# A change to a kernel

A Trainium2 kernel in Tile. Each change is traced through the code before it is run; then its result is given, and at the end why.

## The inputs

From the reference program:

~~~python
D_MODEL = 1024
BATCH = 1
SEQ = 1024
DEPTH = 1
DEC_BATCH = 8
DEC_SEQ = 1
PAST_LEN = 8192
PAGE_SIZE = 128
SB_HEADS = 8
SB_HEAD_DIM = 64
SB_WIDTH = SB_HEADS * SB_HEAD_DIM
SB_BLOCK = 128
SB_BIAS_INIT = -8.0
GLA_HEADS = 4
GLA_HEAD_K = 64
GLA_HEAD_V = 128
GLA_K_WIDTH = GLA_HEADS * GLA_HEAD_K
GLA_V_WIDTH = GLA_HEADS * GLA_HEAD_V
GLA_GATE_RANK = 16
GLA_TAU = 16.0
GLA_CHUNK = 64
D_FF = 4 * D_MODEL
ALPHA = (2.0 * DEPTH) ** 0.25
BETA = (8.0 * DEPTH) ** -0.25
LN_EPS = 1e-5
GN_EPS = 1e-6
IN_SPLITS = (SB_WIDTH, SB_WIDTH, SB_WIDTH, GLA_K_WIDTH, GLA_K_WIDTH, GLA_V_WIDTH, GLA_V_WIDTH,
             GLA_GATE_RANK, D_MODEL, D_MODEL)
N_IN = 3 * SB_WIDTH + 2 * GLA_K_WIDTH + 2 * GLA_V_WIDTH + GLA_GATE_RANK + 2 * D_MODEL
kernel_name = "stickbreak_gla_deepnorm_adaln_step"
_first_inputs = setup_inputs
_narrow_inputs = setup_inputs
~~~

The reference program's inputs, by name, type and shape:

~~~text
x_prompt: float32 [1, 1024, 1024]
x_sample: float32 [8, 1, 1024]
cache_k: float32 [1, 640, 128, 8, 64]
cache_v: float32 [1, 640, 128, 8, 64]
state_gla: float32 [1, 8, 4, 64, 128]
page_table: int32 [8, 64]
c_prompt: float32 [1, 1024]
c_sample: float32 [8, 1024]
w_ada: float32 [1, 1024, 6144]
b_ada: float32 [1, 6144]
w_in: float32 [1, 1024, 5136]
sb_bias: float32 [1, 8]
w_gla_g2: float32 [1, 16, 256]
b_gla_g: float32 [1, 256]
gla_norm_g: float32 [1, 128]
w_up_a: float32 [1, 512, 1024]
w_up_b: float32 [1, 512, 1024]
w_o: float32 [1, 1024, 1024]
ln1_g: float32 [1, 1024]
ln1_b: float32 [1, 1024]
w_ff1: float32 [1, 1024, 4096]
w_ff2: float32 [1, 4096, 1024]
ln2_g: float32 [1, 1024]
ln2_b: float32 [1, 1024]
~~~

## The kernel

This version passes the check below. Parts that the changes do not touch are left out, as marked.

~~~python
import heapq
from contextlib import ExitStack
import numpy as np
import concourse.bass as bass
import concourse.tile as tile
from concourse import mybir
from concourse._compat import with_exitstack
F32 = mybir.dt.float32
F32R = mybir.dt.float32r
I32 = mybir.dt.int32
U8 = mybir.dt.uint8
AF = mybir.ActivationFunctionType
ALU = mybir.AluOpType
AX = mybir.AxisListType
PSUM = bass.MemoryType.PSUM
P = 128
# ... lines 17 to 21 left out
ALPHA = 2.0 ** 0.25
LN_EPS = 1e-5
GN_EPS = 1e-6
C_Q, C_K, C_V = 0, 512, 1024
# ... lines 26 to 34 stand in the diff
    def spawn(self, gen, lag=0.0):
        heapq.heappush(self.q, (self.t + lag, self.n, gen, None))
        self.n += 1
    def one(self):
        due, n, gen, cond = heapq.heappop(self.q)
        self.t = max(self.t, due)
        if cond is not None and not cond():
            heapq.heappush(self.q, (self.t + 0.5, n, gen, cond))
            return
        w = next(gen, "end")
        if w != "end":
            lag, cond = (0.0, w) if callable(w) else (w or 0.0, None)
            heapq.heappush(self.q, (self.t + lag, n, gen, cond))
    def due(self, budget=1.5):
        until = self.t + budget
        polled = 0
# ... lines 51 to 73 stand in the diff
            self.one()
@with_exitstack
def tile_trunk_step(ctx: ExitStack, tc: tile.TileContext, i: dict, o: dict):
    nc = tc.nc
    V, S, G, E = nc.vector, nc.scalar, nc.gpsimd, nc.tensor
    cp = ctx.enter_context(tc.tile_pool(name="cp", bufs=1))
    sb = ctx.enter_context(tc.tile_pool(name="sb", bufs=1))
    ps = ctx.enter_context(tc.tile_pool(name="ps", bufs=1, space=PSUM))
# ... lines 82 to 88 stand in the diff
        return sb.tile([P, 512], F32R, tag="b1", name=name, bufs=16)
    def b2(name):
        return sb.tile([P, 512], F32R, tag="b2", name=name, bufs=16)
    def small(shape, name, dt=F32):
        return sb.tile(list(shape), dt, tag="small", name=name, bufs=5)
    def lns(shape, name):
        return sb.tile(list(shape), F32, tag="lns", name=name, bufs=10)
    def raw(shape, name):
        return sb.tile(list(shape), F32, tag="raw", name=name, bufs=N_RAW)
    def kvt(shape, name):
        return sb.tile(list(shape), F32, tag="kv", name=name, bufs=N_KV)
    def dk(shape, name):
        return sb.tile(list(shape), F32, tag="dk", name=name, bufs=4)
    def p_mm(shape=(P, 512), name="pmm"):
        return ps.tile(list(shape), F32, tag="mm", name=name, bufs=2)
    def p_z(shape=(P, 512), name="pz"):
        return ps.tile(list(shape), F32, tag="z", name=name, bufs=2)
    def p_big(x, shape=(P, 512), name="pbig"):
        return (p_mm, p_z)[x % 2](shape, name)
    def p_tr(shape=(P, 512), name="ptr"):
        return ps.tile(list(shape), F32, tag="tr", name=name, bufs=2)
    flow = Flow()
    def mm(out, lhsT, rhs, start, stop, **kw):
        n = 1
        for x in out.shape[1:]:
            n *= x
        passes, m = (1, 128) if lhsT.dtype == F32R else (4, max(32, out.shape[0]))
        flow.t += max(0.03, n * passes / 2400.0 * (m / 128.0 if m < 128 else 1.0))
        return E.matmul(out, lhsT, rhs, start=start, stop=stop, **kw)
# ... lines 118 to 122 left out
    w_ada, w_in = i["w_ada"][0], i["w_in"][0]
    w_up = (i["w_up_a"][0], i["w_up_b"][0])
# ... lines 125 to 137 left out
    d_gv = [[tc.dram_tile([512, 256], F32, name=f"d_gv{n}{c}") for c in range(2)] for n in range(2)]
    d_o = [[[tc.dram_tile([P, 512], F32, name=f"d_o{x}{k}{n}") for n in range(2)] for k in range(4)] for x in range(2)]
# ... lines 140 to 144 left out
    ident = cp.tile([P, P], F32, name="ident")
    G.memset(ident, 0.0)
    G.affine_select(ident, ident, [[-1, P]], ALU.not_equal, 1.0, base=0, channel_multiplier=1)
    sel = cp.tile([P, 8], F32, name="sel")
# ... lines 149 to 173 left out
    gmask = cp.tile([P, 4, P], U8, name="gmask")
    V.tensor_copy(gmask, gm_f[:, None, :].to_broadcast([P, 4, P]))
    hm_f = hk([P, 512], "hm_f")
    V.memset(hm_f, 0.0)
    for q in range(4):
        V.tensor_copy(
            hm_f[32 * q : 32 * q + 8].rearrange("p (h d) -> p h d", d=64),
            ident[0:8, 0:8, None].to_broadcast([8, 8, 64]),
# ... lines 182 to 190 stand in the diff
    nc.scalar.dma_start(bias_b, i["sb_bias"][0].partition_broadcast(P))
    nbias_b = cp.tile([P, HS], F32, name="nbias_b")
    V.tensor_scalar(nbias_b, bias_b, -1.0, None, ALU.mult)
    bias_c = cp.tile([P, 2], F32, name="bias_c")
    for h in range(HS):
        nc.scalar.dma_start(bias_c[16 * h : 16 * h + 16, 0:1], i["sb_bias"][0, h : h + 1].partition_broadcast(16))
    V.tensor_scalar(bias_c[:, 1:2], bias_c[:, 0:1], -1.0, None, ALU.mult)
    gnorm = cp.tile([P, 1], F32, name="gnorm")
# ... lines 199 to 206 stand in the diff
            idx[32 * g : 32 * g + 32].rearrange("p (b j) -> p b j", b=NB),
            i["page_table"].rearrange("b (j a) -> a b j", a=4)[g].partition_broadcast(32),
        )
    pid = cp.tile([P, 1], I32, name="pid")
# ... lines 211 to 213 left out
    V.tensor_tensor(idx, idx, pid.to_broadcast([P, NB * 16]), ALU.add)
    def ln_stats(xs, n):
# ... lines 216 to 228 left out
    def split(src, hi, lo, eng=None):
        S.activation(hi, src, AF.Copy)
        (eng or G).tensor_tensor(lo, src, hi.bitcast(F32), ALU.subtract)
    def load_split(src_ap, a, b, name):
        r = raw([P, a, b], name)
        nc.sync.dma_start(r, src_ap)
        h = sb.tile([P, a, b], F32R, tag="whi", name=name + "h", bufs=N_W)
        lo = sb.tile([P, a, b], F32R, tag="wlo", name=name + "l", bufs=N_W)
        split(r, h, lo)
        return r, h, lo
    def w_cols(w, c0, n):
        return w[:, c0 : c0 + n].rearrange("(k p) c -> p k c", p=P)
# ... lines 241 to 250 left out
    done = set()
# ... lines 252 to 260 left out
    def ada(g):
        for j in range(4):
            c0 = 2048 * g + 512 * j
            nc.scalar.dma_start(ada_acc[32 * j : 32 * j + 32], i["b_ada"][0, c0 : c0 + 512].partition_broadcast(32))
        pa = p_mm(name="pa") if g == 0 else None
        for k in range(8):
            r = kvt([P, 2048], "ra")
            nc.sync.dma_start(r, w_ada[P * k : P * k + P, 2048 * g : 2048 * g + 2048])
            if g:
                yield ADA_LAG
                pa = p_tr(name="pa")
# ... lines 272 to 291 left out
        if g in (1, 2):
            j0 = 0 if g == 1 else 2
            for j in range(2):
                jj = j0 + j
# ... lines 296 to 303 stand in the diff
        for k in range(8):
            pt = p_tr([P, 4, P], "pT")
            for t in range(4):
                turn(pt[:, t, :], xts[t][k // 4][:, P * (k % 4) : P * (k % 4) + P], ident)
            evac(k, pt.rearrange("p a b -> p (a b)"))
    def sample_T(xs, scale, shift, dst):
        pt = p_tr([P, 8, 8], "psT")
        for k in range(8):
            turn(pt[:, k, :], xs[k // 4][0:8, P * (k % 4) : P * (k % 4) + P], ident[0:8, 0:8])
        t = small([P, 2, 4, 8], "tsT")
# ... lines 314 to 323 left out
            xw = sb.tile([P, D], F32, tag=("whi", "wlo")[t % 2], name="xw", bufs=N_W)
# ... lines 325 to 332 left out
    xst = raw([8, D], "xst")
    nc.scalar.dma_start(xst, x_s)
    xsn = [hk([8, 512], f"xsn{h}") for h in range(2)]
    normed(xsn, (xst[:, 0:512], xst[:, 512:1024]), 8)
    for _ in ada0:
        pass
    sample_T(xsn, ada_smp("sc1"), ada_smp("sh1"), hsT)
    for n in range(2):
        for k in range(8):
            t = xnT[n][k]
# ... lines 343 to 350 stand in the diff
        for k in range(8):
            mm(p[:m], w[0][:, k, c], hhi[k][n], start=k == 0, stop=False)
            mm(p[:m], w[1][:, k, c], hhi[k][n], start=False, stop=False)
            mm(p[:m], w[0][:, k, c], hlo[k][n], start=False, stop=k == 7)
            if k % 2 and k < 7:
                yield
        return p[:m]
    def smp(r, n, slot, nat=None):
        pp = p_tr([P, P], "psm")
        for kk in range(2):
            for j in range(4):
                k = 4 * kk + j
                mm(pp[32 * j : 32 * j + 32, :n], hsT[:, k, :], r[:, k, :n], start=kk == 0, stop=kk == 1)
        part = small([P, P], "part")
        S.activation(part[:, :n], pp[:, :n], AF.Copy)
        def rest():
            if slot is not None:
                p2 = p_tr([P, 8], "ps2")
                mm(p2[:n, 0:8], part[:, :n], sel, start=True, stop=True)
                S.activation(sT[:n, slot, :], p2[:n, 0:8], AF.Copy)
                done.add(("sT", slot))
            if nat is not None:
                p3 = p_tr([8, P], "ps3")
                mm(p3[:, :n], sel, part[:, :n], start=True, stop=True)
                nat(p3[:, :n])
            yield 0.0
        flow.spawn(rest(), SLAG)
    def nat_proj(c0, out, scr, nat, slot=None):
        def sums(part, cc):
            p3 = p_tr([8, 256], "ps3n")
            mm(p3, sel, part, start=True, stop=True)
            V.tensor_copy(nat[:, 256 * cc : 256 * cc + 256], p3)
            if slot is not None:
                p2 = p_tr([P, 2, 8], "pgv")
                for c in range(2):
                    mm(p2[:, c, :], part[:, P * c : P * c + P], sel, start=True, stop=True)
                V.tensor_copy(sT[:, slot + 2 * cc : slot + 2 * cc + 2, :], p2)
            done.add(("nats", c0, cc))
            yield 0.0
        for cc in range(2):
            c1 = c0 + 256 * cc
            ws = []
            pn = p_tr([P, 256], "pns")
            for kk in range(2):
                r, h, lo = load_split(
                    w_in[512 * kk : 512 * kk + 512, c1 : c1 + 256].rearrange("(k p) c -> p k c", p=P), 4, 256, "wn"
                )
                for k in range(4):
                    mm(pn[32 * k : 32 * k + 32], hsT[:, 4 * kk + k, :], r[:, k, :], start=kk == 0, stop=kk == 1)
                ws.append((h, lo))
            part = hk([P, 256], "partn")
            S.activation(part, pn, AF.Copy)
            flow.spawn(sums(part, cc), SLAG)
            for t in range(8):
                n, c = t // 4, slice(P * (t % 4), P * (t % 4) + P)
                p = p_big(t, [P, 256])
                for k in range(8):
                    h, lo = ws[k // 4]
                    mm(p, hhi[k][n][:, c], h[:, k % 4, :], start=k == 0, stop=False)
                    mm(p, hhi[k][n][:, c], lo[:, k % 4, :], start=False, stop=False)
                    mm(p, hlo[k][n][:, c], h[:, k % 4, :], start=False, stop=k == 7)
                    if k == 3:
                        yield
                vt = hk([P, 256], "vnat")
                S.activation(vt, p, AF.Copy)
                if out is not None:
                    nc.scalar.dma_start(out[P * t : P * t + P, 256 * cc : 256 * cc + 256], vt)
                nc.scalar.dma_start(scr[n][cc][P * (t % 4) : P * (t % 4) + P, :], vt)
                yield
            done.add(("nat", c0, cc))
    for c in range(4):
        r = raw([P, 8, P], "wq")
        nc.sync.dma_start(r, w_cols(w_in, C_Q + P * c, P))
        def to_q(p, c=c):
            S.activation(q_nat[:, P * c : P * c + P], p, AF.Copy)
            done.add(("q", c))
        smp(r, P, None, to_q)
    osT = cp.tile([P, 4, 32], F32, name="osT")
    V.memset(osT, 0.0)
    def gather(src, b, j, name):
        t = kvt([P, 2048], name)
        G.indirect_dma_start(t, None, src, bass.IndirectOffsetOnAxis(ap=idx[:, 16 * b + j : 16 * b + j + 1], axis=0))
        return t
# ... lines 434 to 452 stand in the diff
        for r in range(4):
            turn(pt[:, r, :], z[:, r].rearrange("p h j -> p (h j)"), ident)
        sg = dk([P, 512], "sgd")
        kp = dk([P, 513], "kpd")
        V.memset(kp[:, 512:513], 1.0)
        for dst, bcol, sc in ((sg, 0, 0.125), (kp, 1, -0.125)):
            S.activation(
                dst[:, 0:512].rearrange("c (p r) -> c r p", r=4), pt, AF.Sigmoid,
                bias=bias_c[:, bcol : bcol + 1], scale=sc,
            )
        V.tensor_tensor_scan(
            kp[:, 0:512][:, ::-1], kp[:, 0:512][:, ::-1], zcol.to_broadcast([P, 512]), 1.0, ALU.mult, ALU.max
        )
        yield 7.0
# ... lines 467 to 480 stand in the diff
        yield 6.0
        wT = dk([P, 4, 16, 8], "wT")
        pt = p_tr([P, 4, P], "pwT")
        for r in range(4):
            turn(pt[:, r, :], sg.rearrange("c (p r) -> c r p", r=4)[:, r, :], ident)
        S.activation(wT.rearrange("p r j h -> p r h j"), pt.rearrange("p r (h j) -> p r h j", h=8), AF.Copy)
        done.add(("kp", b))
        flow.spawn(v_task(b, wT), 1.0)
    def v_task(b, wT):
# ... lines 490 to 512 left out
        po = p_tr([P, 4], "posT")
# ... lines 514 to 520 left out
        rg = slice(64 * h2, 64 * h2 + 64)
# ... lines 522 to 524 left out
        for s0 in range(512 * ((n - 1) // 512), -1, -512):
# ... lines 526 to 546 left out
        ws = {}
        for nm, c0 in (("q", C_Q), ("k", C_K)):
# ... lines 549 to 594 left out
    def attn_back(hp, t, h2, ats, vp, ob, need):
        for ent in ats.values():
            sg, _, w = ent
# ... lines 598 to 606 left out
        po = p_z([P, P], "po")
        rg = slice(64 * h2, 64 * h2 + 64)
# ... lines 609 to 617 left out
    def log_sig(dst, x, b, tmp):
        S.activation(tmp, x, AF.Abs, bias=b)
        S.activation(tmp, tmp, AF.Exp, scale=-1.0)
        S.activation(tmp, tmp, AF.Ln, bias=1.0)
        V.tensor_scalar(dst, x, b, 0.0, ALU.add, ALU.min)
        V.tensor_tensor(dst, dst, tmp, ALU.subtract)
    def rms_gate(o_ap, gate, dst, n):
        sq = hk([P, 512], "sq")
        S.activation(sq[:, :n], o_ap, AF.Square)
        yield 3.0
        pm = p_tr()
        mm(pm[:, :n], ones, sq[:, :n], start=True, stop=True)
        S.activation(sq[:, :n], pm[:, :n], AF.Sqrt, bias=eps_gn, scale=1.0 / P)
# ... lines 631 to 644 stand in the diff
        hl = small([P, 8, 16], "wglh", F32R)
# ... lines 646 to 698 stand in the diff
            V.tensor_tensor_scan(b[:, cs], ones[:, 0:64], tmp[:, cs], 0.0, ALU.mult, ALU.add)
        ki, ke, eb = (fa([P, 512], x) for x in ("ki", "ke", "eb"))
        S.activation(eb, b, AF.Exp, scale=1.0 / 16)
        S.activation(ki, b, AF.Exp, scale=-1.0 / 16)
        b3 = b.rearrange("p (c x) -> p c x", x=64)
        V.tensor_tensor(
# ... lines 705 to 714 stand in the diff
            turn(pt[:, t, :], ke[:, P * t : P * t + P], ident)
        S.activation(ken, pt, AF.Copy)
        gv = [mid([P, 2, 256], f"gv{x}") for x in range(2)]
        for x in range(2):
            nc.sync.dma_start(gv[x], d_gv[n][hp][256 * x : 256 * x + 256, :].rearrange("(t p) c -> p t c", p=P))
        sa = [hk([P, 4, P], f"sa{x}") for x in range(2)]
        V.tensor_copy(sa[0][:, 0, :], s_car[hp])
        yield 4.0
        for half in range(2):
            pu = p_tr([P, 4, P], "pu")
            for cc in range(4):
# ... lines 726 to 733 left out
                V.scalar_tensor_tensor(
                    nxt, sa[c // 4][:, c % 4, :], eb[:, 64 * c + 63 : 64 * c + 64], pu[:, cc, :], ALU.mult, ALU.add
                )
            yield 2.0
        if n == 1:
            nc.scalar.dma_start(ns_p[2 * hp : 2 * hp + 2].rearrange("h k v -> (h k) v"), s_car[hp])
        yield 2.0
        for h2 in range(2):
            rg = slice(64 * h2, 64 * h2 + 64)
            pa = p_tr([P, 4, P], "patt")
# ... lines 744 to 759 stand in the diff
                    ci = 2 * t + x
                    mm(
# ... lines 762 to 778 stand in the diff
                    s0[hp][x], st0[4 * x : 4 * x + 4, 2 * hp : 2 * hp + 2].rearrange("b h k v -> (h k) b v")
                )
        gs = hk([P, 512], "gs")
# ... lines 782 to 785 left out
        ot = gs[:, 160:192].rearrange("p (a c b) -> p a c b", a=2, b=8)
        sr = gs[:, 192:224].rearrange("p (h b) -> p h b", b=8)
# ... lines 788 to 794 stand in the diff
        S.activation(inv, la, AF.Exp, scale=-1.0 / 16)
        V.scalar_tensor_tensor(qd, qT, 0.125, dec_, ALU.mult, ALU.mult)
        V.tensor_tensor(inv, inv, kT2, ALU.mult)
        V.tensor_tensor(inv, inv, qd, ALU.mult)
        for dst, src in ((qm, qd), (am, inv)):
            V.memset(dst, 0.0)
            for h2 in range(2):
                rg = slice(64 * h2, 64 * h2 + 64)
                V.tensor_copy(dst[rg, :, :, h2], src[rg])
        yield 5.0
        pa = p_tr([P, 32], "patts")
        mm(pa, ones, am.rearrange("p a b c -> p (a b c)"), start=True, stop=True)
        pi = p_z([P, 32], "pinter")
        for hp in range(2):
            for b in range(8):
                mm(pi[:, 16 * hp + 2 * b : 16 * hp + 2 * b + 2], s0[hp][b // 4][:, b % 4, :], qm[:, hp, b, :], start=True, stop=True)
        gvT = sT[:, SL_GV : SL_GV + 4, :].rearrange("p (a c) b -> p a c b", a=2)
        V.tensor_tensor(ot, pa.rearrange("p (a b c) -> p a c b", a=2, b=8), gvT, ALU.mult)
        V.tensor_tensor(ot, pi.rearrange("p (a b c) -> p a c b", a=2, b=8), ot, ALU.add)
        grT = sT[:, SL_GR : SL_GR + 4, :]
        S.activation(sr, grT, AF.Sigmoid)
        V.tensor_tensor(sr, sr, grT, ALU.mult)
# ... lines 817 to 822 stand in the diff
                pv = p_tr([P, P], "pvb")
                for h2 in range(2):
                    h = 2 * hp + h2
                    mm(
                        pv[64 * h2 : 64 * h2 + 64], ident[32:40, 32 + b : 33 + b].to_broadcast([8, 64]),
                        gv_nat[:, P * h : P * h + P], start=True, stop=True,
                    )
                V.tensor_scalar(s0[hp][b // 4][:, b % 4, :], s0[hp][b // 4][:, b % 4, :], dec_[:, hp, b : b + 1], None, ALU.mult)
                V.scalar_tensor_tensor(
                    s0[hp][b // 4][:, b % 4, :], pv, kT2[:, hp, b : b + 1], s0[hp][b // 4][:, b % 4, :], ALU.mult, ALU.add
                )
                yield 1.5
            for x in range(2):
                nc.scalar.dma_start(
                    ns_s[4 * x : 4 * x + 4, 2 * hp : 2 * hp + 2].rearrange("b h k v -> (h k) b v"), s0[hp][x]
# ... lines 838 to 857 stand in the diff
            t = alloc([P, 512], "row")
            nc.sync.dma_start(t, vec[512 * h : 512 * h + 512].partition_broadcast(P))
            out.append(t)
        return out
    def sub_ln(xs, n, g_t, b_t):
        normed(xs, xs, n)
        for h in range(2):
            G.tensor_tensor(xs[h][:n], xs[h][:n], g_t[h][:n], ALU.mult)
            G.tensor_tensor(xs[h][:n], xs[h][:n], b_t[h][:n], ALU.add)
    def halves(dram, n, name, alloc=hk):
        out = []
        for h in range(2):
            t = alloc([n, 512], name)
            nc.sync.dma_start(t, dram[:, 512 * h : 512 * h + 512])
            out.append(t)
        return out
    def sample_rows(*drams):
        t = kvt([8, 4, 512], "srow")
        for x, dram in enumerate(drams):
            nc.sync.dma_start(t[:, 2 * x : 2 * x + 2, :], dram.rearrange("b (h c) -> b h c", h=2))
        return [[t[:, 2 * x + h, :] for h in range(2)] for x in range(2)]
    def store(dram, xs, n):
        for h in range(2):
            nc.scalar.dma_start(dram[:, 512 * h : 512 * h + 512], xs[h][:n])
# ... lines 882 to 888 stand in the diff
                r = hk([P, 512], "or")
                nc.sync.dma_start(r, d_o[x][k][n])
# ... lines 891 to 913 stand in the diff
                acc.append(g)
                yield
            V.tensor_tensor(acc[0], acc[0], acc[1], ALU.add)
            h, lo = b2("mh"), b2("ml")
            split(acc[0], h, lo)
            mh.append((h, lo))
    def wo_tiles(cc):
        ws = []
        for kk in range(2):
            ws.append(load_split(
                w_o[512 * kk : 512 * kk + 512, 256 * cc : 256 * cc + 256].rearrange("(k p) c -> p k c", p=P),
                4, 256, "wo",
            ))
# ... lines 927 to 932 stand in the diff
            cs = slice(256 * (cc % 2), 256 * (cc % 2) + 256)
            hf = cc // 2
            ws = wo_tiles(cc)
            for t in range(4):
                c = slice(P * t, P * t + P)
                p = p_big(t, [P, 256])
                for k in range(8):
                    _, h, lo = ws[k // 4]
                    mm(p, mh[k][0][:, c], h[:, k % 4, :], start=k == 0, stop=False)
                    mm(p, mh[k][0][:, c], lo[:, k % 4, :], start=False, stop=False)
# ... lines 943 to 945 left out
                tmp = hk([P, 256], "tmp")
                V.tensor_tensor(tmp, gt_t[hf][:, cs], p, ALU.mult)
                V.scalar_tensor_tensor(xr[t][hf][:, cs], xr[t][hf][:, cs], ALPHA, tmp, ALU.mult, ALU.add)
# ... lines 949 to 952 left out
                    store(d_xn[4 * n + t], xr[t], P)
# ... lines 954 to 999 stand in the diff
        normed(xs, xs, 8)
        yield 12.0
        sample_T(xs, ada_smp("sc2"), ada_smp("sh2"), h2s)
        done.add("h2s")
    def second_in(n, h2, alloc):
        for hf in range(2):
            xs = []
            for t in range(4):
                x = hk([P, 512], "x1")
                nc.sync.dma_start(x, d_xn[4 * n + t][:, 512 * hf : 512 * hf + 512])
                xs.append(x)
            yield 9.0
            for kk in range(4):
# ... lines 1013 to 1020 left out
                h, lo = alloc("h2h"), alloc("h2l")
# ... lines 1022 to 1025 left out
    def ffn(n, h2, smpl):
# ... lines 1027 to 1032 left out
        def up_smp(u, part):
            p2 = p_tr([P, 8], "pfs2")
# ... lines 1035 to 1119 left out
        for t in range(4):
            xs = halves(d_x1[4 * n + t], P, "xf")
# ... lines 1122 to 1124 left out
        ws = yield from load_down(us)
        if smpl:
            part = hk([P, 512], "partf2")
            S.activation(part, pfs, AF.Copy)
            xs, gts = sample_rows(d_x1s, d_gate[1][1:9])
            yield 3.0
            for cc in range(2):
                p3 = p_tr([8, 512], "pfs3")
# ... lines 1133 to 1139 left out
        for t in range(4):
            tt = 512 * n + P * t
            for cc in range(2):
                p = down_tile(us, ws, t, cc)
                tmp = hk([P, 512], "tmpf")
                V.tensor_tensor(tmp, gt_t[cc], p, ALU.mult)
                V.tensor_tensor(f[t][cc], f[t][cc], tmp, ALU.add)
# ... lines 1147 to 1149 left out
            for h in range(2):
                S.activation(f[t][h], f[t][h], AF.Identity, bias=nm, scale=rs)
                G.tensor_tensor(f[t][h], f[t][h], g_t[h], ALU.mult)
# ... lines 1153 to 1175 stand in the diff
        yield from mix_up(1, mhb)
        flow.spawn(second_in(0, h2a, b1))
        yield from mix_out(1, mhb)
# ... lines 1179 to 1197 stand in the diff
    "ln1_g", "ln1_b", "w_ff1", "w_ff2", "ln2_g", "ln2_b",
]
# ... lines 1200 to 1227 left out
~~~

## The check

Each version is built for the chip and then run in the instruction-level simulator with its race detector on. The run must end, and the outputs must be finite and agree with the reference within bounds. A version can fail by a data race, a semaphore race, a deadlock, NaN or inf, wrong values, a read of memory that it has not written, or a refusal by the build. The simulator fills memory that was never written with NaN and refuses most reads of bytes that still belong to an earlier tile. Tile gives a tile its slot at its first write; tiles of one tag take their slots in the order in which the code first writes them, while other ready work may be reordered; a deadlock over slots is found when the kernel is built.

## Change 1, to the kernel above

~~~diff
--- before.py
+++ after.py
@@ -26,9 +26,9 @@
 C_GQ, C_GK, C_GV, C_GR, C_GL = 1536, 1792, 2048, 2560, 3072
 C_BA, C_BB = 3088, 4112
 ADA_LAG, SLAG = 16.0, 3.0
-K_PACE, V_LAG = 8.5, 9.0
+K_PACE, K_LAG, V_LAG = 8.5, 4.0, 9.0
 A_LAG, A_PACE, B_LAG, SG_MAX = 8.0, 2.0, 3.0, 5
-N_HK, N_RAW, N_W, N_KV = 9, 3, 3, 3
+N_HK, N_MID, N_RAW, N_W, N_KV = 8, 10, 3, 3, 3
 class Flow:
     def __init__(self):
         self.t, self.q, self.n = 0.0, [], 0
@@ -51,23 +51,35 @@
         while self.q and self.q[0][0] <= min(self.t, until) and polled < 40:
             polled += 1
             self.one()
-    def until(self, cond, fill):
-        idle, end = 0, None
-        if not callable(cond):
-            end = self.t + cond
-        while (self.t < end) if end is not None else (not cond()):
-            if next(fill, "end") != "end":
-                self.due()
-            elif end is not None and (not self.q or self.q[0][0] >= end):
-                self.t = end
+    def run(self, streams):
+        wait = [None] * len(streams)
+        idle = 0
+        def ready(x):
+            w = wait[x]
+            return w is None or (w() if callable(w) else self.t >= w)
+        while streams:
+            for x in range(len(streams)):
+                if ready(x):
+                    break
             else:
+                times = [w for w in wait if w is not None and not callable(w)]
+                if times and (not self.q or self.q[0][0] > min(times)):
+                    self.t = max(self.t, min(times))
+                    continue
                 idle += 1
                 assert self.q and idle < 100000, "nothing left that could go on"
                 self.one()
-    def run(self, heavy, fill=iter(())):
-        for w in heavy:
-            if w is not None:
-                self.until(w, fill)
+                continue
+            idle = 0
+            wait[x] = None
+            w = next(streams[x], "end")
+            while w is None:
+                self.due()
+                w = next(streams[x], "end")
+            if w == "end":
+                del streams[x], wait[x]
+            else:
+                wait[x] = w if callable(w) else self.t + w
             self.due()
     def drain(self):
         while self.q:
@@ -82,7 +94,7 @@
     def hk(shape, name, dt=F32):
         return sb.tile(list(shape), dt, tag="hk", name=name, bufs=N_HK)
     def mid(shape, name, dt=F32):
-        return sb.tile(list(shape), dt, tag="mid", name=name, bufs=8)
+        return sb.tile(list(shape), dt, tag="mid", name=name, bufs=N_MID)
     def fa(shape, name, dt=F32):
         return sb.tile(list(shape), dt, tag="fa", name=name, bufs=8)
     def b1(name):
@@ -182,9 +194,11 @@
         )
     hmask = cp.tile([P, 512], U8, name="hmask")
     V.tensor_copy(hmask, hm_f)
-    seg0 = cp.tile([1, 8, 16], F32, name="seg0")
+    nat = cp.tile([P, 512], F32, name="nat")
+    q_nat, gv_nat, v_nat = nat[0:8], nat[32:40], nat[64:72]
+    seg0, seg1 = (nat[96:97, P * x : P * x + P].rearrange("o (h j) -> o h j", h=8) for x in range(2))
+    crow = nat[96:97, 256:384]
     V.memset(seg0, 0.0)
-    seg1 = cp.tile([1, 8, 16], F32, name="seg1")
     V.memset(seg1, 0.0)
     V.memset(seg1[:, :, 15:16], 1.0)
     bias_b = cp.tile([P, HS], F32, name="bias_b")
@@ -199,8 +213,9 @@
     nc.scalar.dma_start(gnorm, i["gla_norm_g"].rearrange("o (p u) -> (o p) u", u=1))
     bgla = cp.tile([P, 2], F32, name="bgla")
     nc.scalar.dma_start(bgla, i["b_gla_g"].rearrange("o (c p) -> (o p) c", p=P))
-    wg2 = cp.tile([16, 256], F32, name="wg2")
-    nc.scalar.dma_start(wg2, i["w_gla_g2"][0])
+    wg2 = cp.tile([P, 256], F32, name="wg2")
+    for q in range(4):
+        nc.scalar.dma_start(wg2[32 * q : 32 * q + 16], i["w_gla_g2"][0])
     idx = cp.tile([P, NB * 16], I32, name="idx")
     for g in range(4):
         G.dma_start(
@@ -296,8 +311,8 @@
                 nc.scalar.dma_start(d_gate[g - 1][:, 512 * j : 512 * j + 512], adn[32 * jj : 32 * jj + 9])
         done.add(f"ada{g}")
         yield 0.0
-    hhi = [[b1(f"hhi{k}_{n}") for n in range(2)] for k in range(8)]
-    hlo = [[b2(f"hlo{k}_{n}") for n in range(2)] for k in range(8)]
+    hhi = [[(b1, b2)[n](f"hhi{k}_{n}") for n in range(2)] for k in range(8)]
+    hlo = [[(b1, b2)[n](f"hlo{k}_{n}") for n in range(2)] for k in range(8)]
     hsT = cp.tile([P, 8, 32], F32, name="hsT")
     V.memset(hsT, 0.0)
     def transposed(xts, evac):
@@ -343,8 +358,6 @@
             V.tensor_scalar(t, t, ada_col("sc1", k), ada_col("sh1", k), ALU.mult, ALU.add)
             split(t, hhi[k][n], hlo[k][n], V if n == 0 or k % 2 else G)
     sT = cp.tile([P, 41, 8], F32, name="sT")
-    nat = cp.tile([P, 512], F32, name="nat")
-    q_nat, gv_nat, v_nat = nat[0:8], nat[32:40], nat[64:72]
     def proj_T(w, c, n):
         p = p_mm()
         m = c.stop - c.start
@@ -434,19 +447,23 @@
     def k_task():
         yield lambda: all(("q", c) in done for c in range(4))
         for b in range(NB):
-            if b > 1:
-                yield lambda: ("kp", b - 2) in done
+            if b:
+                yield lambda: ("kd", b - 1) in done and (b == 1 or ("kp", b - 2) in done)
             z = dk([P, 4, 8, 16], "z")
             qb = ps.tile([P, 512], F32, tag="qb", name="qb", bufs=1)
             mm(qb, ident[0:8, b : b + 1].to_broadcast([8, P]), q_nat, start=True, stop=True)
             for j in range(16):
                 kt = gather(ck, b, j, "kt")
-                k3 = kt.rearrange("p (r c) -> p r c", c=512)
-                V.tensor_tensor(k3, k3, qb[:, None, :].to_broadcast([P, 4, 512]), ALU.mult)
-                V.tensor_reduce(z[:, :, :, j], kt.rearrange("p (r h d) -> p r h d", r=4, h=8), AX.X, ALU.add)
+                flow.spawn(k_dot(j, z, qb, kt), K_LAG)
                 yield K_PACE if b else 0.6 * K_PACE
-            flow.spawn(k_post(b, z), 8.0)
+            flow.spawn(k_post(b, z), K_LAG + 6.0)
+    def k_dot(j, z, qb, kt):
+        k3 = kt.rearrange("p (r c) -> p r c", c=512)
+        V.tensor_tensor(k3, k3, qb[:, None, :].to_broadcast([P, 4, 512]), ALU.mult)
+        V.tensor_reduce(z[:, :, :, j], kt.rearrange("p (r h d) -> p r h d", r=4, h=8), AX.X, ALU.add)
+        yield 0.0
     def k_post(b, z):
+        done.add(("kd", b))
         if b > 1:
             yield lambda: ("v", b - 2) in done
         pt = p_tr([P, 4, P], "pzT")
@@ -467,14 +484,13 @@
         pr = p_tr([1, 8, 16], "prow")
         mm(pr.rearrange("o h j -> o (h j)"), kp[:, 0:1], ident, start=True, stop=True)
         V.tensor_copy(seg0[:, :, 0:15], pr[:, :, 1:16])
-        row = sb.tile([1, P], F32, tag="row", name="crow", bufs=1)
         V.tensor_tensor_scan(
-            row[:, ::-1], seg0.rearrange("o h j -> o (h j)")[:, ::-1],
+            crow[:, ::-1], seg0.rearrange("o h j -> o (h j)")[:, ::-1],
             seg1.rearrange("o h j -> o (h j)")[:, ::-1], 1.0, ALU.mult, ALU.max,
         )
         yield 5.0
         pc = p_tr([P, 1], "pcol")
-        mm(pc, row, ident[0:1, 0:1], start=True, stop=True)
+        mm(pc, crow, ident[96:97, 96:97], start=True, stop=True)
         col = sb.tile([P, 1], F32, tag="col", name="ccol", bufs=2)
         S.activation(col, pc, AF.Copy)
         V.scalar_tensor_tensor(sg, sg, col, kp[:, 1:513], ALU.mult, ALU.mult)
@@ -631,14 +647,13 @@
         V.reciprocal(sq[:, :n], sq[:, :n])
         V.tensor_tensor(sq[:, :n], sq[:, :n], o_ap, ALU.mult)
         V.scalar_tensor_tensor(dst, sq[:, :n], gnorm, gate, ALU.mult, ALU.mult)
-    gmt = [cp.tile([P, 4, P], F32, name=f"gmt{x}") for x in range(2)]
-    for x in range(2):
-        V.memset(gmt[x], 0.0)
+    gmt = cp.tile([P, 4, P], F32, name="gmt")
+    V.memset(gmt, 0.0)
     ogs = cp.tile([P, 4, 32], F32, name="ogs")
     V.memset(ogs, 0.0)
     SL_GQ, SL_GK, SL_GV, SL_GR, SL_GL, SL_BA, SL_BB = 12, 14, 16, 20, 24, 25, 33
     s_car = [cp.tile([P, P], F32, name=f"s_car{hp}") for hp in range(2)]
-    glive = [0, 0]
+    glT = cp.tile([P, 256], F32, name="glT")
     def gla():
         rl = small([P, 8, 16], "wgl")
         nc.sync.dma_start(rl, w_cols(w_in, C_GL, 16))
@@ -646,53 +661,55 @@
         ll = small([P, 8, 16], "wgll", F32R)
         split(rl, hl, ll)
         smp(rl, 16, SL_GL)
-        glT = []
         for n in range(2):
             p = yield from proj_T((hl, ll), slice(0, 16), n)
-            g = mid([16, 512], f"glT{n}")
-            S.activation(g, p, AF.Copy)
-            glT.append(g)
+            for x in range(2):
+                q = 2 * n + x
+                S.activation(glT[32 * q : 32 * q + 16], p[:, 256 * x : 256 * x + 256], AF.Copy)
             yield
         for hp in range(2):
-            dcy = [None, None]
-            for n in range(2):
-                flow.spawn(gla_decay(hp, n, glT, dcy), 3.0)
-            srs = []
-            if hp:
-                yield lambda: ("core", 0, 1) in done
-            for h2 in range(2):
-                wr = load_split(w_cols(w_in, C_GR + P * (2 * hp + h2), P), 8, P, "wgr")
-                smp(wr[0], P, SL_GR + 2 * hp + h2)
-                for n in range(2):
+            V.memset(s_car[hp], 0.0)
+        before = None
+        for n in range(2):
+            for hp in range(2):
+                if before is not None:
+                    yield lambda before=before: ("core",) + before in done
+                before = (hp, n)
+                dcy = []
+                flow.spawn(gla_decay(hp, n, dcy), 3.0)
+                srs = []
+                for h2 in range(2):
+                    wr = load_split(w_cols(w_in, C_GR + P * (2 * hp + h2), P), 8, P, "wgr")
+                    if n == 0:
+                        smp(wr[0], P, SL_GR + 2 * hp + h2)
                     p = yield from proj_T(wr[1:], slice(0, P), n)
                     sr = mid([P, 512], f"sr{n}")
                     S.activation(sr, p, AF.Sigmoid)
                     V.tensor_tensor(sr, sr, p, ALU.mult)
                     srs.append(sr)
                     yield
-            yield lambda: None not in dcy
-            wq = load_split(w_cols(w_in, C_GQ + P * hp, P), 8, P, "wgq")
-            smp(wq[0], P, SL_GQ + hp)
-            wk = load_split(w_cols(w_in, C_GK + P * hp, P), 8, P, "wgk")
-            smp(wk[0], P, SL_GK + hp)
-            V.memset(s_car[hp], 0.0)
-            for n in range(2):
-                ki, ke, eb = dcy[n]
+                wq = load_split(w_cols(w_in, C_GQ + P * hp, P), 8, P, "wgq")
+                if n == 0:
+                    smp(wq[0], P, SL_GQ + hp)
+                yield lambda: len(dcy) > 0
+                ki, ke, eb = dcy
                 qd = fa([P, 512], "qd")
                 p = yield from proj_T(wq[1:], slice(0, P), n)
                 V.scalar_tensor_tensor(qd, p, 0.125, eb, ALU.mult, ALU.mult)
                 yield
+                wk = load_split(w_cols(w_in, C_GK + P * hp, P), 8, P, "wgk")
+                if n == 0:
+                    smp(wk[0], P, SL_GK + hp)
                 p = yield from proj_T(wk[1:], slice(0, P), n)
                 V.tensor_tensor(ki, ki, p, ALU.mult)
                 V.tensor_tensor(ke, ke, p, ALU.mult)
-                yield
                 flow.spawn(gla_core(hp, n, qd, ki, ke, eb, srs), 4.0)
-    def gla_decay(hp, n, glT, dcy):
-        yield lambda: glive[0] < 2
-        glive[0] += 1
+    def gla_decay(hp, n, dcy):
         b, tmp = hk([P, 512], "b"), hk([P, 512], "gtmp")
         p = p_tr()
-        mm(p, wg2[:, P * hp : P * hp + P], glT[n], start=True, stop=True)
+        for x in range(2):
+            q = slice(32 * (2 * n + x), 32 * (2 * n + x) + 16)
+            mm(p[:, 256 * x : 256 * x + 256], wg2[q, P * hp : P * hp + P], glT[q], start=True, stop=True)
         log_sig(tmp, p, bgla[:, hp : hp + 1], b)
         for c in range(8):
             cs = slice(64 * c, 64 * c + 64)
@@ -705,10 +722,9 @@
             ke.rearrange("p (c x) -> p c x", x=64), b3[:, :, 63:64].to_broadcast([P, 8, 64]), b3, ALU.subtract
         )
         S.activation(ke, ke, AF.Exp, scale=1.0 / 16)
-        dcy[n] = (ki, ke, eb)
+        dcy += [ki, ke, eb]
+        yield 0.0
     def gla_core(hp, n, qd, ki, ke, eb, srs):
-        yield lambda: glive[1] == 0
-        glive[1] = 1
         ken = hk([P, 4, P], "ken")
         pt = p_tr([P, 4, P], "pke")
         for t in range(4):
@@ -744,16 +760,13 @@
             for t in range(4):
                 c = slice(P * t, P * t + P)
                 mm(pa[:, t, :], ki[rg, c], qd[rg, c], start=True, stop=True)
-            V.copy_predicated(gmt[h2], gmask, pa)
-            yield 1.5
-        yield 3.0
-        for h2 in range(2):
-            rg = slice(64 * h2, 64 * h2 + 64)
+            V.copy_predicated(gmt, gmask, pa)
+            yield 4.0
             po = p_z([P, 512], "pgo")
             for t in range(4):
                 oc = po[:, P * t : P * t + P]
                 mm(
-                    oc, gv[t // 2][:, t % 2, P * h2 : P * h2 + P], gmt[h2][:, t, :], start=t == 0, stop=False,
+                    oc, gv[t // 2][:, t % 2, P * h2 : P * h2 + P], gmt[:, t, :], start=t == 0, stop=False,
                     skip_group_check=True,
                 )
                 for x in range(2):
@@ -762,17 +775,20 @@
                         oc[:, 64 * x : 64 * x + 64], sa[ci // 4][rg, ci % 4, :], qd[rg, 64 * ci : 64 * ci + 64],
                         start=False, stop=t == 3 and x == 1, skip_group_check=True,
                     )
-            og = hk([P, 512], "og")
-            if h2:
-                glive[1] = 0
-            yield from rms_gate(po, srs[2 * h2 + n], og, 512)
-            nc.scalar.dma_start(d_o[1][2 * hp + h2][n], og)
-            yield 1.0
-        glive[0] -= 1
-        done.add(("core", hp, n))
+            flow.spawn(gla_out(hp, n, h2, po, srs[h2]), 3.0)
+            yield 3.0
+    def gla_out(hp, n, h2, po, sr):
+        og = hk([P, 512], "og")
+        yield from rms_gate(po, sr, og, 512)
+        nc.scalar.dma_start(d_o[1][2 * hp + h2][n], og)
+        if h2:
+            done.add(("core", hp, n))
     def gla_sample():
+        yield lambda: all(("sT", x) in done for x in range(SL_GQ, SL_BA) if not SL_GV <= x < SL_GV + 4)
+        yield lambda: all(("nats", C_GV, x) in done for x in range(2))
         qT, kT2 = sT[:, SL_GQ : SL_GQ + 2, :], sT[:, SL_GK : SL_GK + 2, :]
-        s0 = [[dk([P, 4, P], f"s0_{hp}{x}") for x in range(2)] for hp in range(2)]
+        s0t = kvt([P, 2, 2, 4, P], "s0")
+        s0 = [[s0t[:, hp, x] for x in range(2)] for hp in range(2)]
         for hp in range(2):
             for x in range(2):
                 nc.sync.dma_start(
@@ -788,7 +804,7 @@
         og = gs[:, 224:256]
         for hp in range(2):
             p = p_tr([P, 8], "plas")
-            mm(p, wg2[:, P * hp : P * hp + P], sT[0:16, SL_GL, :], start=True, stop=True)
+            mm(p, wg2[0:16, P * hp : P * hp + P], sT[0:16, SL_GL, :], start=True, stop=True)
             log_sig(la[:, hp], p, bgla[:, hp : hp + 1], tm[:, hp])
         yield 6.0
         S.activation(dec_, la, AF.Exp, scale=1.0 / 16)
@@ -817,6 +833,7 @@
         yield 2.0
         yield from rms_gate(ot.rearrange("p a c b -> p (a c b)"), sr.rearrange("p h b -> p (h b)"), og, 32)
         V.tensor_copy(ogs[:, :, 0:8], og.rearrange("p (h b) -> p h b", b=8))
+        done.add("ogs")
         yield 3.0
         for hp in range(2):
             for b in range(8):
@@ -838,20 +855,27 @@
                 )
             yield 3.0
     def branch_gates():
-        for x, (c0, slot) in enumerate(((C_BA, SL_BA), (C_BB, SL_BB))):
-            for m in range(8):
-                w = load_split(w_cols(w_in, c0 + P * m, P), 8, P, "wbr")
-                smp(w[0], P, slot + m)
-                for n in range(2):
-                    p = yield from proj_T(w[1:], slice(0, P), n)
+        blocks = [(x, m) for x in range(2) for m in range(8)]
+        while blocks:
+            some = blocks[: 3 if len(blocks) == 3 else 1]
+            del blocks[: len(some)]
+            ws = []
+            for n in range(2):
+                for y, (x, m) in enumerate(some):
+                    if n == 0:
+                        ws.append(load_split(w_cols(w_in, (C_BA, C_BB)[x] + P * m, P), 8, P, "wbr"))
+                        smp(ws[y][0], P, (SL_BA, SL_BB)[x] + m)
+                    p = yield from proj_T(ws[y][1:], slice(0, P), n)
                     g = hk([P, 512], "brg")
                     S.activation(g, p, AF.Sigmoid)
                     nc.scalar.dma_start(d_br[x][m][n], g)
-                    yield
-        done.add("gates")
+                    yield 0.0
+                if not blocks:
+                    done.add(("gates", n))
     def sample_gates():
         yield lambda: all(("sT", SL_BA + m) in done for m in range(16))
         S.activation(sT[:, SL_BA : SL_BA + 16, :], sT[:, SL_BA : SL_BA + 16, :], AF.Sigmoid)
+        done.add("gates_s")
     def rows(vec, alloc=hk):
         out = []
         for h in range(2):
@@ -882,7 +906,7 @@
     ms, h2s = hsT, cT
     def mix_up(n, mh):
         yield lambda: all(("attn", hp, 4 * n + t) in done for hp in range(4) for t in range(4))
-        yield lambda: ("core", 0, n) in done and ("core", 1, n) in done
+        yield lambda: ("core", 0, n) in done and ("core", 1, n) in done and ("gates", n) in done
         ohl = []
         for x in range(2):
             for k in range(4):
@@ -891,23 +915,24 @@
                 h, lo = b1("oh"), b1("ol")
                 split(r, h, lo, V)
                 ohl.append((h, lo))
-        yield 8.0
+        yield 9.0
         for m in range(8):
             acc = []
+            r = raw([P, 2, 4, P], "ru")
+            wh = sb.tile([P, 2, 4, P], F32R, tag="whi", name="wuh", bufs=N_W)
+            wl = sb.tile([P, 2, 4, P], F32R, tag="wlo", name="wul", bufs=N_W)
             for x in range(2):
-                r = raw([P, 4, P], "ru")
-                nc.sync.dma_start(r, w_up[x][:, P * m : P * m + P].rearrange("(k p) c -> p k c", p=P))
-                wh = sb.tile([P, 4, P], F32R, tag="whi", name="wuh", bufs=N_W)
-                wl = sb.tile([P, 4, P], F32R, tag="wlo", name="wul", bufs=N_W)
-                split(r, wh, wl)
+                nc.sync.dma_start(r[:, x], w_up[x][:, P * m : P * m + P].rearrange("(k p) c -> p k c", p=P))
+            split(r, wh, wl)
+            for x in range(2):
                 g = hk([P, 512], "g")
                 nc.sync.dma_start(g, d_br[x][m][n])
-                p = p_mm()
+                p = p_big(x)
                 for k in range(4):
                     h, lo = ohl[4 * x + k]
-                    mm(p, wh[:, k, :], h, start=k == 0, stop=False)
-                    mm(p, wl[:, k, :], h, start=False, stop=False)
-                    mm(p, wh[:, k, :], lo, start=False, stop=k == 3)
+                    mm(p, wh[:, x, k, :], h, start=k == 0, stop=False)
+                    mm(p, wl[:, x, k, :], h, start=False, stop=False)
+                    mm(p, wh[:, x, k, :], lo, start=False, stop=k == 3)
                     if k == 1:
                         yield
                 V.tensor_tensor(g, g, p, ALU.mult)
@@ -927,6 +952,8 @@
         return ws
     def mix_out(n, mh):
         yield lambda: "ada1" in done and "ada2" in done and ("core", 1, 1) in done
+        yield lambda: all(("attn", hp, 7) in done for hp in range(4))
+        yield 3.0
         gt_t, g_t, b_t = rows(d_gate[0][0], fa), rows(i["ln1_g"][0], fa), rows(i["ln1_b"][0], fa)
         xr = [halves(x_p[512 * n + P * t : 512 * n + P * t + P], P, "xr", mid) for t in range(4)]
         for cc in range(4):
@@ -954,46 +981,58 @@
                 yield
     def mix_sample():
         V.memset(h2s, 0.0)
-        for m in range(8):
-            for x in range(2):
-                r = raw([P, 4, P], "ru")
-                nc.sync.dma_start(r, w_up[x][:, P * m : P * m + P].rearrange("(k p) c -> p k c", p=P))
-                pp = p_tr([P, P], "pups")
+        got = []
+        def up_sum(x, m0, part):
+            p2 = p_tr([P, 2, 8], "pups2")
+            for c in range(2):
+                mm(p2[:, c, :], part[:, P * c : P * c + P], sel, start=True, stop=True)
+            sl = (SL_BA, SL_BB)[x] + m0
+            V.tensor_tensor(sT[:, sl : sl + 2, :], sT[:, sl : sl + 2, :], p2, ALU.mult)
+            got.append(0)
+            yield 0.0
+        for x in (1, 0):
+            if x == 0:
+                yield lambda: "decode" in done
+            for m0 in range(0, 8, 2):
+                r = raw([P, 4, 256], "rus")
+                nc.sync.dma_start(r, w_up[x][:, P * m0 : P * m0 + 256].rearrange("(k p) c -> p k c", p=P))
+                yield 4.0
+                pp = p_tr([P, 256], "pups")
                 src = (osT, ogs)[x]
                 for k in range(4):
                     mm(pp[32 * k : 32 * k + 32], src[:, k, :], r[:, k, :], start=True, stop=True)
-                part = small([P, P], "partu")
+                part = hk([P, 256], "partu")
                 S.activation(part, pp, AF.Copy)
-                yield SLAG
-                p2 = p_tr([P, 8], "pups2")
-                mm(p2, part, sel, start=True, stop=True)
-                gate = sT[:, (SL_BA, SL_BB)[x] + m, :]
-                if x == 0:
-                    V.tensor_tensor(ms[:, m, 0:8], gate, p2, ALU.mult)
-                else:
-                    V.tensor_tensor(gate, gate, p2, ALU.mult)
-                    V.tensor_tensor(ms[:, m, 0:8], ms[:, m, 0:8], gate, ALU.add)
-                yield 1.0
+                flow.spawn(up_sum(x, m0, part), SLAG)
+        yield lambda: len(got) == 8
+        V.tensor_tensor(ms[:, :, 0:8], sT[:, SL_BA : SL_BA + 8, :], sT[:, SL_BB : SL_BB + 8, :], ALU.add)
         xs, gts = sample_rows(x_s, d_gate[0][1:9])
-        for cc in range(4):
+        def out_sum(cc, part):
             cs = slice(256 * (cc % 2), 256 * (cc % 2) + 256)
             hf = cc // 2
-            pn = p_tr([P, 256], "pos")
+            p3 = p_tr([8, 256], "pos2")
+            mm(p3, sel, part, start=True, stop=True)
+            V.tensor_tensor(gts[hf][:, cs], gts[hf][:, cs], p3, ALU.mult)
+            V.scalar_tensor_tensor(xs[hf][:, cs], xs[hf][:, cs], ALPHA, gts[hf][:, cs], ALU.mult, ALU.add)
+            got.append(0)
+            yield 0.0
+        for cc in range(4):
+            rr = []
             for kk in range(2):
                 r = raw([P, 4, 256], "wos")
                 nc.sync.dma_start(
                     r, w_o[512 * kk : 512 * kk + 512, 256 * cc : 256 * cc + 256].rearrange("(k p) c -> p k c", p=P)
                 )
+                rr.append(r)
+            yield 5.0
+            pn = p_tr([P, 256], "pos")
+            for kk in range(2):
                 for k in range(4):
-                    mm(pn[32 * k : 32 * k + 32], ms[:, 4 * kk + k, :], r[:, k, :], start=kk == 0, stop=kk == 1)
+                    mm(pn[32 * k : 32 * k + 32], ms[:, 4 * kk + k, :], rr[kk][:, k, :], start=kk == 0, stop=kk == 1)
             part = hk([P, 256], "parto")
-            V.tensor_copy(part, pn)
-            yield SLAG
-            p3 = p_tr([8, 256], "pos2")
-            mm(p3, sel, part, start=True, stop=True)
-            V.tensor_tensor(gts[hf][:, cs], gts[hf][:, cs], p3, ALU.mult)
-            V.scalar_tensor_tensor(xs[hf][:, cs], xs[hf][:, cs], ALPHA, gts[hf][:, cs], ALU.mult, ALU.add)
-            yield 1.0
+            S.activation(part, pn, AF.Copy)
+            flow.spawn(out_sum(cc, part), SLAG)
+        yield lambda: len(got) == 12
         g_t, b_t = sample_rows(i["ln1_g"][0].partition_broadcast(8), i["ln1_b"][0].partition_broadcast(8))
         sub_ln(xs, 8, g_t, b_t)
         store(d_x1s, xs, 8)
@@ -1153,23 +1192,13 @@
                 G.tensor_tensor(f[t][h], f[t][h], b_t[h], ALU.add)
             store(y_p[tt : tt + P], f[t], P)
             yield
-    gates = branch_gates()
-    def samples():
-        yield lambda: "decode" in done
-        yield from gla_sample()
-        yield from mix_sample()
     h2a, h2b = [], []
-    def program():
+    def main():
         yield from nat_proj(C_V, nv_p, d_v, v_nat)
-        flow.spawn(v_smp())
         for hp in range(4):
             if hp:
                 yield lambda: ("attn", hp - 1, 7) in done and ("k_out", hp - 1) in done
             yield from attn_proj(hp)
-        yield from nat_proj(C_GV, None, d_gv, gv_nat, SL_GV)
-        yield lambda: ("attn", 3, 7) in done and ("k_out", 3) in done
-        yield from gla()
-        yield from gates
         mha, mhb = [], []
         yield from mix_up(0, mha)
         yield from mix_out(0, mha)
@@ -1179,19 +1208,27 @@
         flow.spawn(second_in(1, h2b, b2), 60.0)
         yield from ffn(0, h2a, False)
         yield from ffn(1, h2b, True)
+    def second():
+        yield from nat_proj(C_GV, None, d_gv, gv_nat, SL_GV)
+        yield from gla()
     def v_smp():
         yield lambda: all(("nats", C_V, cc) in done for cc in range(2))
         nc.scalar.dma_start(nv_s, v_nat)
     def conditioning():
         for g in (1, 2):
             yield from ada(g)
+    def samples():
+        yield from gla_sample()
+        yield lambda: ("core", 1, 1) in done and "gates_s" in done
+        yield from mix_sample()
     flow.spawn(k_task())
     flow.spawn(conditioning(), 20.0)
     flow.spawn(sample_gates(), 50.0)
     flow.spawn(samples(), 100.0)
-    flow.run(program(), gates)
+    flow.spawn(v_smp(), 20.0)
+    flow.run([main(), second(), branch_gates()])
     flow.drain()
-    print('flow', flow.t)
+    print("flow", flow.t)
 _INS = [
     "x_prompt", "x_sample", "cache_k", "cache_v", "state_gla", "page_table", "c_prompt", "c_sample",
     "w_ada", "b_ada", "w_in", "sb_bias", "w_gla_g2", "b_gla_g", "gla_norm_g", "w_up_a", "w_up_b", "w_o",
~~~

### Trace

1. The hunks in order.
- Constants: `hk` goes from 9 to 8 slots, `mid` from 8 to 10, `K_LAG` is new.
- `Flow.run`: three streams, switched only at a non-None yield.
- `nat` moves up; `seg0`, `seg1`, `crow` now live on its partition 96.
- `wg2` becomes `[P, 256]`, four copies at partitions 0, 32, 64, 96.
- `hhi`/`hlo`: tag `b1` for n=0, `b2` for n=1.
- `k_task`: the dot products move into the spawned `k_dot`; `("kd", b)` is new; tags `kv`, `dk`, `qb`.
- `k_post`: `crow` replaces `row`; the matmul operands start at partition 96.
- One `gmt`; `glT` becomes `[P, 256]` in `cp`.
- `gla`: n outer, hp inner; `gla_decay` issues two matmuls into one `p_tr()` tile.
- `gla_core`/`gla_out`: `po` (tag `z`) is read by a spawned task.
- `gla_sample`: `s0` in one `kv` tile, new waits.
- `branch_gates`, `mix_up`, `mix_out`, `mix_sample`: regrouped loads, waits, spawned sums.
- `main`, `second`, `samples`: new order.

2. SBUF growth, per partition. `hk` loses a slot of `[P, 513]` or `[P, 512]` size, about 2 KiB (`hk` tiles printed are 2048 B). `mid` gains 2 × 2048 = 4096 B. One `gmt` goes: −2048 B. `glT` adds 1024 B. `seg0`, `seg1`, `row` go: −1536 B. `wg2` stays 1024 B. `s0t` is 2·2·4·128·4 = 8192 B, equal to `[P, 2048]` fp32. `ru` is 2·4·128·4 = 4096 B, equal to `wq`. Net: −2048 + 4096 − 2048 + 1024 − 1536 = −512 B. Space shrinks.

3. Partition 96 of `nat`. Does `crow` overlap `seg0` or `seg1`? Columns are 0:128, 128:256 and 256:384, disjoint, and apart from partitions 0:8, 32:40, 64:72. Both scan inputs start at partition 96, so they share a quadrant. `mm(pc, crow, ident[96:97, 96:97])` has both operands at row 96 and `ident[96, 96]` is 1. `seg0[:, :, 15]` is written by the `memset`, and the scan writes all 128 columns of `crow` before the matmul. `V.tensor_copy(seg0[:, :, 0:15], pr[:, :, 1:16])` now moves partition 0 to partition 96. The Trainium skill page "VectorE: DVE Perf Modes" treats a differing output start quadrant as a hold and refuses only differing SBUF inputs; this copy has one input. Legal.

4. `k_task` timing. For b=0 the pace is 0.6 × 8.5 = 5.1 and `K_LAG` is 4.0. `k_dot(j)` is due at T+4.0, the next gather at T+5.1, so the heap pops `k_dot(j)` first. `k_post` is spawned after the last yield, at lag 10, so `k_dot(15)` is traced earlier and all 16 columns of `z` are written before `turn` reads them. Is `qb` (one slot) rewritten under a reader? Batch b waits on `("kd", b - 1)`, which `k_post` adds after `k_dot(15)`. The lambda reads `b` while the generator is suspended, so it sees the right value. Closed by `yield lambda: ("kd", b - 1) in done`.

5. `glT` writes. For n=0: q=0 gives `glT[0:16] = p[:, 0:256]`, q=1 gives `glT[32:48] = p[:, 256:512]`. For n=1: q=2 gives `glT[64:80]`, q=3 gives `glT[96:112]`. All four are traced before the first `gla_decay` is spawned. `wg2` is loaded on the same four ranges. Only written partitions are read, and token order in `p` is preserved.

6. The two matmuls of `gla_decay`. `p = p_tr()` is `[128, 512]` fp32: 2048 B per partition, exactly one bank. For hp=0, n=0:
- x=0: `mm(p[:, 0:256], wg2[0:16, 0:128], glT[0:16])`, operands start at partition 0, row tile 0.
- x=1: `mm(p[:, 256:512], wg2[32:48, 0:128], glT[32:48])`, operands start at partition 32, row tile 32.
For n=1 the rows are 64 and 96. Each output covers 128 partitions, all four quadrants of the same bank.

7. Does the second `start=True` spoil the first half? It clears the written-bits of the bank but leaves the data, and nothing accumulates afterwards. Values survive that.

8. Can the two writes overlap in time? The Trainium skill page "TensorE: Matmul & The Clock Gate" states that matmuls whose operands sit in distinct row groups run concurrently, starting a few nanoseconds apart. The page "PSUM — Partial Sum Buffer" states that different row tiles may not reach one bank at the same time, that software must order them, and that such a pair on one bank and quadrant raised the collision error from 4 columns up. Here each writes 256 columns. Does anything order them? The two `mm` calls are consecutive in the loop `for x in range(2)` with no yield. They write disjoint columns, so no data dependency joins them. Tile gives two TensorE instructions only queue order within a bank, and two row tiles of one tiling mode whose outputs share a quadrant of one bank, with nothing between them that orders them, need separate PSUM tiles. Both share the single tile `p`. The old code issued one matmul with K=16 at row 0. This is a PSUM bank conflict on the first `gla_decay` (hp=0, n=0) and on all four calls.

9. `gmt` as one tile. Per h2: `copy_predicated` writes it, then the `po` matmuls read it, then h2=1 writes it again; Tile orders that write after the reads. The masked entries keep the zeros of the `memset`. `srs` now holds two entries per (hp, n), indexed `srs[h2]`, and is rebound per trip after being passed by value to the spawn. Consistent. The removed `glive` counters are replaced by the wait on `("core",) + before`, which admits one core at a time.

10. Slot pressure, tag `z` (2 slots). `po` of h2=0 is released by `gla_out`, whose `rms_gate` yields 3.0 before its last read at about lag 6. Meanwhile `main` may allocate `p_z` tiles in `attn_back`, whose lines are left out. A slot cycle is possible but cannot be formed from the printed lines. In `branch_gates`, 16 blocks go one at a time until 3 remain; those 3 fill `N_W` = 3 exactly, and every yield there is `0.0`, so another stream can ask for `whi`. A fourth load would wait on readers traced later; a wait of `0.0` is ready at once, but `main` and `second` come first in the scan. By then `second` is likely finished, and `mix_up` loads only after `("gates", n)`: `mix_up(0)` passes after the n=0 round, then yields 9.0, during which three `proj_T` of 24 matmuls at 0.21 each run up to the deadline. A stream resumes only at the `yield 0.0`; after two projections (10.2) `main` is ready and writes `wh` into a slot freed by block 0. Its readers are already traced, so no cycle.

11. `mix_sample`. `ms` is `hsT`, overwritten after `"gates_s"` and `("core", 1, 1)`, when all `smp` reads of the gates and of `gla` are traced. The `smp` reads in `attn_proj` are left out; `"decode"` gates the write in time only. `ogs` is written in `gla_sample` before use. `got` counts 8, then 12, matching 2 × 4 `up_sum` and 4 `out_sum`.

12. Weighing. The pair of matmuls in step 8 writes one bank from row tiles 0 and 32 with nothing between them, on every schedule. A slot deadlock at build would be met earlier, but step 10 shows it only as possible. The overwrite of `hsT` is later and uncertain. The forecast is a PSUM bank conflict in `gla_decay`.

Verdict before the run: it fails with a data race (chance of passing: 17 in 100).

### Result

The version failed with a data race.

~~~text
PsumBankConflict: PSUM bank conflict (core 0): PE WRITE(ptr_2614) and the earlier PE WRITE(ptr_2614) both use PSUM bank 0, partitions 0-31, and nothing orders them: the earlier instruction is PE instruction #1300 and engine PE is only synchronized with PE instructions through #1281. PSUM collision: two Tensor Engine matmuls from different row tiles (stationary operands at SBUF partitions 0 and 32, tiling mode 32x128) write the same PSUM bank quadrant (partitions 0-127 and 0-127) without ordering. The PE array runs different row tiles of one tiling mode concurrently; on trn2 this is NRT error 1004 (PSUM_COLLISION) at 4 or more fp32 columns per matmul and silently wrong sums at 1-2 columns.
Prior Instruction I-2615 :  PE Matmult wait:S[Activation_49]>=188 out=[dt.float32@ptr_2614_set:[[512, 128], [1, 256]]] in=[dt.float32@glT_684_set:[[256, 16], [1, 256]], dt.float32@wg2_205_set:[[256, 16], [1, 128]]] start_tensor_calc=True stop_tensor_calc=True tile_size=(32, 128) tile_position=(0, 0) 
Current Instruction I-2616 :  PE Matmult out=[dt.float32@ptr_2614_set+256:[[512, 128], [1, 256]]] in=[dt.float32@glT_684_set+8192:[[256, 16], [1, 256]], dt.float32@wg2_205_set+8192:[[256, 16], [1, 128]]] start_tensor_calc=True stop_tensor_calc=True tile_size=(32, 128) tile_position=(32, 0)  update:S[PE_49]+=2
~~~

## Trying a fix

Step 8 found this: `ptr_2614` is the `p = p_tr()` of `gla_decay`, I-2615 and I-2616 its `x` = 0 and 1 matmuls, operands at partitions 0 and 32. Here, with nothing else to order the two matmuls, each row tile needs its own PSUM tile; `log_sig` works elementwise, so halving it keeps the compact `glT`.

~~~diff
--- before.py
+++ after.py
@@ -707,9 +707,10 @@
     def gla_decay(hp, n, dcy):
         b, tmp = hk([P, 512], "b"), hk([P, 512], "gtmp")
-        p = p_tr()
         for x in range(2):
             q = slice(32 * (2 * n + x), 32 * (2 * n + x) + 16)
-            mm(p[:, 256 * x : 256 * x + 256], wg2[q, P * hp : P * hp + P], glT[q], start=True, stop=True)
-        log_sig(tmp, p, bgla[:, hp : hp + 1], b)
+            c = slice(256 * x, 256 * x + 256)
+            p = p_tr([P, 256])
+            mm(p, wg2[q, P * hp : P * hp + P], glT[q], start=True, stop=True)
+            log_sig(tmp[:, c], p, bgla[:, hp : hp + 1], b[:, c])
         for c in range(8):
             cs = slice(64 * c, 64 * c + 64)
~~~

Each row tile now writes its own `p_tr([P, 256])`; a reused slot waits for the `log_sig` reads. Two allocations of tag `tr` follow one another without a yield, and all readers of the first are traced before the second, so two slots suffice. The halves fill all 512 columns of `tmp` before the scans. The stopped run leaves later code unproved: the overwrite of `hsT` and `cT` in `mix_sample` remains the chief risk. Chance of passing: 66 in 100.

The patched version passed the check.

The run shows that the pair in `gla_decay` no longer writes one bank unordered and that the later code, with the overwrites of `hsT` and `cT`, passes; the patched version was not run on a chip. The patch cures the fault. It gives up the single 512-column `log_sig`: its five instructions are issued once per half, and each call takes two `tr` tiles.

## Why change 1 failed

Different row tiles may not access one PSUM bank at once, and software must order them; this is the rule of the Trainium skill page "PSUM — Partial Sum Buffer" cited in step 8. Before the change, `gla_decay` issued one matmul at row 0, so no pair existed. A chip would be harmed: the collision error is reported from 4 columns up, and these matmuls write 256.

The trace in hindsight. The forecast before the run was right; steps 6 and 8 decided it. Step 10 is right that the readers of block 0 are traced before `main` writes `wh`, but its count of three `proj_T` during the wait of 9.0 is false: after `done.add(("gates", n))` for n=0 the same stream goes on through the n=1 projection of block 0 before `main` can resume, so at most two remain. Step 2 offers `[P, 513]` as a possible size of an `hk` slot; that shape is `kp`, a `dk` tile, and the net of −512 B, counted with 2048 B, is not affected. The build succeeded, so no slot cycle arises, here or on tag `z`. The `hsT` doubt of step 11 stands unchanged in the patched version and did not fail there. Steps 10 and 11 rested on left-out lines of `attn_back` and `attn_proj`.

To carry over. When matmuls of one tiling mode come from different row tiles (operands that start at partitions 0, 32, 64 or 96), check whether their outputs share a quadrant of one PSUM bank with nothing that orders them. Disjoint columns and queue order do not suffice: give each row tile its own PSUM tile, or make the later matmul wait for the earlier one.
